# A change to a kernel

A Trainium2 kernel in raw Bass. Each change is traced through the code before it is run; then its result is given, and at the end why.

## The inputs

From the reference program:

~~~python
D_MODEL = 1024
BATCH = 1
SEQ = 512
DEPTH = 1
HEAD_DIM = 64
D_MIX = D_MODEL
N_FOX = (3 * D_MIX // 8) // HEAD_DIM
N_MOBA = (3 * D_MIX // 8) // HEAD_DIM
D_FOX = N_FOX * HEAD_DIM
D_MOBA = N_MOBA * HEAD_DIM
D_LRU = D_MIX - D_FOX - D_MOBA
LRU_GROUP = HEAD_DIM
N_LRU_GROUPS = D_LRU // LRU_GROUP
N_OUT_HEADS = D_MIX // HEAD_DIM
Q_BLOCK = 128
MOBA_BLOCK = 256
MOBA_TOPK = 3
MOBA_Q_CHUNK = 64
CONV_WIDTH = 4
LRU_C = 8.0
D_FF = -(-8 * D_MODEL // (3 * 256)) * 256
ALPHA = (2 * DEPTH) ** 0.25
BETA = (8 * DEPTH) ** -0.25
LN_EPS = 1e-5
RMS_EPS = 1e-6
NEG = -1e30
IN_SIZES = [D_FOX, D_FOX, D_FOX, N_FOX,
            D_MOBA, D_MOBA, D_MOBA,
            D_LRU, D_LRU]
N_IN = sum(IN_SIZES)
IN_SPLITS = [int(s) for s in np.cumsum(IN_SIZES)[:-1]]
kernel_name = "hymba_fox_moba_rglru_deepnorm"
~~~

The reference program's inputs, by name, type and shape:

~~~text
x: float32 [1, 512, 1024]
w_in: float32 [1, 1024, 2822]
b_fgate: float32 [1, 6]
conv_w: float32 [1, 4, 256]
conv_b: float32 [1, 256]
w_rgate: float32 [1, 4, 64, 64]
b_rgate: float32 [1, 256]
w_igate: float32 [1, 4, 64, 64]
b_igate: float32 [1, 256]
lru_lambda: float32 [1, 256]
out_norm_g: float32 [1, 1024]
w_out: float32 [1, 1024, 1024]
ln1_g: float32 [1, 1024]
ln1_b: float32 [1, 1024]
w_ffn_gate: float32 [1, 1024, 2816]
w_ffn_up: float32 [1, 1024, 2816]
w_ffn_down: float32 [1, 2816, 1024]
ln2_g: float32 [1, 1024]
ln2_b: float32 [1, 1024]
~~~

## The kernel

This version passes the check below. Parts that the changes do not touch are left out, as marked.

~~~python
import math
from contextlib import ExitStack
import concourse.bass as bass
from concourse import mybir
def hymba_layer(nc, x, w_in, b_fgate, conv_w, conv_b, w_rgate, b_rgate, w_igate, b_igate, lru_lambda,
                out_norm_g, w_out, ln1_g, ln1_b, w_ffn_gate, w_ffn_up, w_ffn_down, ln2_g, ln2_b, out):
    F32 = mybir.dt.float32
    F32R = mybir.dt.float32r
    ALU = mybir.AluOpType
    ACT = mybir.ActivationFunctionType
    P = 128
    _, S, D = x.shape
    DC = D // P
    ST = S // P
    NFOX = b_fgate.shape[1]
    DH = w_rgate.shape[2]
    DLRU = conv_b.shape[1]
    DFOX = NFOX * DH
    DMOBA = D - DLRU - DFOX
    F = w_ffn_gate.shape[2]
    FT = F // P
    CW = conv_w.shape[1]
    H2 = S
    PAIRS = (DFOX + DMOBA) // P
    FOXP = DFOX // P
    MOBAP = DMOBA // P
    LT = DLRU // P
    YT = D // P
    ALPHA = 2 ** 0.25
    SCALE = 1.0 / math.sqrt(DH)
    BIG = 1e30
    LRU_C = 8.0
    LN_EPS = 1e-5
    RMS_EPS = 1e-6
    BN = 512
    C_FQ, C_FK, C_FV, C_FF = 0, DFOX, 2 * DFOX, 3 * DFOX
    C_MQ = C_FF + NFOX
    C_MK = C_MQ + DMOBA
    C_MV = C_MK + DMOBA
    C_LX = C_MV + DMOBA
    C_LG = C_LX + DLRU
    U_FF = 2 * LT
    U_QKV = U_FF + 1
    U_OUT = U_QKV + 3 * PAIRS
    U_FFN = U_OUT + YT
    U_DOWN = U_FFN + 2 * FT
    SLOTS = 4
# ... lines 48 to 54 left out
    NORMS = YT
# ... lines 56 to 58 left out
    common = ctx.enter_context(ExitStack())
    def sb(stack, name, shape, dt=F32):
        return stack.enter_context(nc.sbuf_tensor(name, shape, dt))
    def sem(name):
        return ctx.enter_context(nc.semaphore(name))
    raw = sb(common, "raw", [P, SLOTS, D])
    w_hi = sb(common, "w_hi", [P, SLOTS, D], F32R)
    w_lo = sb(common, "w_lo", [P, SLOTS, D], F32R)
    a_hi = sb(common, "a_hi", [P, DC, S], F32R)
    a_lo = sb(common, "a_lo", [P, DC, S], F32R)
    x_nat = sb(common, "x_nat", [P, ST, D])
    gb = sb(common, "gb", [P, 2, D])
    ident = sb(common, "ident", [P, P])
    stats = sb(common, "stats", [P, 2, D // BN, 6])
    mv = sb(common, "mv", [P, 2, 2])
    eps = sb(common, "eps", [P, 2])
    rstd_ln = sb(common, "rstd_ln", [P, 2])
    mix = ExitStack()
    q_hi = sb(mix, "q_hi", [P, 2, S], F32R)
    q_lo = sb(mix, "q_lo", [P, 2, S], F32R)
    k_hi = sb(mix, "k_hi", [P, 2, S], F32R)
# ... lines 80 to 109 left out
    PT_STRIDE = S - P
    PT_COLS = (ST - 1) * PT_STRIDE + S
# ... lines 112 to 125 left out
    def fg(k):
        return gb[0:NFOX, k // 2, k % 2 * S:(k % 2 + 1) * S] if k < 4 else yn[0:NFOX, YT + 3 - k, :]
    psum = ctx.enter_context(nc.psum_tensor("psum", [P, 8, H2], F32))
    B_SCORE, B_TRANS, B_OUT = 2, 4, 6
# ... lines 130 to 141 left out
    w_hi_done = sem("w_hi_done")
    w_lo_done = sem("w_lo_done")
    unit_used = sem("unit_used")
# ... lines 145 to 184 left out
    rows_mixed = sem("rows_mixed")
    sum_done = sem("sum_done")
    x1_done = sem("x1_done")
    x1_tr = sem("x1_tr")
    x1_hi_done = sem("x1_hi_done")
    x1_lo_done = sem("x1_lo_done")
# ... lines 191 to 197 left out
    var_done = sem("var_done")
    var_log = sem("var_log")
    rstd_ln_done = sem("rstd_ln_done")
    out_ready = sem("out_ready")
    out_stored = [sem("out_stored0"), sem("out_stored1")]
    rows_down = sem("rows_down")
    dve_step = sem("dve_step")
# ... lines 205 to 208 left out
    out_v = out[0].rearrange("(t p) d -> p t d", p=P)
    def f32(ap):
        return ap.bitcast(F32)
    def unit(u):
        return u % SLOTS
    def score_no(p, i, h):
        return (p * ST + i) * 2 + h + 1
    def by_key(buf, h, i):
        row = buf[:, h, i * P:(i + 1) * P]
        return bass.AP(row.tensor, row.offset, [row.ap[0], [PT_STRIDE, i + 1], [1, P]])
    def blocks(bank, n):
        return psum[:, bank, 0:n * P].rearrange("p (j c) -> p j c", c=P)
    def heads(part):
        return vv[:, :, :, part * DH:(part + 1) * DH]
    def v_blocks():
        return psum[:, B_TRANS, :].rearrange("p (t h c) -> p t h c", t=ST, h=2)
    def wait_y(eng, n):
        if n < LT:
            eng.wait_ge(lru_done, n + 1)
        else:
            eng.wait_ge(half_added, 2 * (n - LT) + 2)
    R_CONV, R_CONVB, R_BR = 0, CW * LT, (CW + 1) * LT
    R_BI, R_LAM, R_G = R_BR + LT, R_BR + 2 * LT, R_BR + 3 * LT
    NPAR = R_G + YT
    PAR_DMAS = 7
    DOWN_TURNS = (FT - 6) // 4
    ATANH = [1.0 / (2 * n + 1) for n in range(1, 9)]
    block = ctx.enter_context(nc.Block())
    @block.sync
    def _(sp):
        def load(u, dst, src):
            if u >= SLOTS:
                sp.wait_ge(w_lo_done, u - SLOTS + 1)
            sp.dma_start(dst, src).then_inc(raw_in[unit(u)], 16)
        def by_chunk(u):
            return raw[:, unit(u), :].rearrange("p (c n) -> p c n", c=DC)
        W = D // ST
        for g in range(ST):
            sp.dma_start(x_nat[:, :, g * W:(g + 1) * W], x_v[:, :, g * W:(g + 1) * W]).then_inc(x_in[g], 16)
            if g == 0:
                load(0, by_chunk(0), w_in_v[:, :, proj_col[0]:proj_col[0] + P])
        for u in range(1, U_OUT):
            load(u, by_chunk(u), w_in_v[:, :, proj_col[u]:proj_col[u] + P])
        sp.wait_ge(fox_ready, 4)
        for i, v in enumerate((ln1_g, ln1_b)):
            sp.dma_start(gb[:, i, :], v[0].partition_broadcast(P)).then_inc(gb_in, 16)
        for n, m in enumerate(out_tiles):
            load(U_OUT + n, raw[:, unit(U_OUT + n), :], w_out[0, m * P:(m + 1) * P, :])
        with sp.Fori(0, FT // 2) as it:
            for k in range(4):
                u = U_FFN + k
                sp.wait_ge(w_lo_done, it * 4 + (u - SLOTS + 1))
                sp.dma_start(by_chunk(u), (gate_v, up_v)[k % 2][:, :, bass.ds(it * (2 * P) + (k // 2) * P, P)])\
                  .then_inc(raw_in[unit(u)], 16)
        for i, v in enumerate((ln2_g, ln2_b)):
            sp.wait_ge(x1_done, ST)
            sp.dma_start(gb[:, i, :], v[0].partition_broadcast(P)).then_inc(gb_in, 16)
        for f in range(FT):
            load(U_DOWN + f, raw[:, unit(U_DOWN + f), :], w_ffn_down[0, f * P:(f + 1) * P, :])
        for s in range(ST):
            sp.wait_ge(out_ready, s + 1)
            sp.dma_start(out_v[:, s, :], z[:, s % 2, :]).then_inc(out_stored[s % 2], 16)
        for b in range(2):
            sp.wait_ge(out_stored[b], 16 * (ST // 2))
    @block.gpsimd
    def _(pool):
        steps = [0]
        def settle(ins):
            steps[0] += 1
            ins.then_inc(pool_step, 1)
            pool.wait_ge(pool_step, steps[0])
        settle(nc.gpsimd.memset(ident[:, :], 0.0))
        nc.gpsimd.affine_select(out=ident[:, :], in_=ident[:, :], compare_op=ALU.not_equal, fill=1.0, base=0,
                                pattern=[[-1, P]], channel_multiplier=1).then_inc(ident_made, 1)
        settle(nc.gpsimd.memset(gate_w[:, :, :], 0.0))
        for g, w in enumerate((w_rgate, w_igate)):
            for t in range(LT):
                for b in range(2):
                    pool.dma_start(gate_w[b * DH:(b + 1) * DH, g * LT + t, b * DH:(b + 1) * DH],
                                   w[0, 2 * t + b, :, :]).then_inc(gate_in, 16)
        nc.gpsimd.memset(xb[:, :, 0:CW - 1], 0.0).then_inc(pad_made, 1)
        settle(nc.gpsimd.memset(eps[:, 0:1], RMS_EPS))
        settle(nc.gpsimd.memset(eps[:, 1:2], LN_EPS))
# ... lines 292 to 308 left out
        def add_times(dst, a, c, b):
            settle(nc.gpsimd.tensor_scalar(fg(0), a, c, None, ALU.add))
            settle(nc.gpsimd.tensor_tensor(dst, fg(0), b, ALU.mult))
        pool.wait_ge(logexp_done, 4)
        pool.wait_ge(ff_read, 1)
        settle(nc.gpsimd.tensor_scalar(fg(3), fg(1), 8.0 / 49, -24.0 / 49, ALU.mult, ALU.add))
        for _ in range(3):
# ... lines 316 to 323 left out
        settle(nc.gpsimd.tensor_scalar(fg(5), fg(5), 2.0, None, ALU.mult))
        nc.gpsimd.tensor_tensor(fg(0), fg(5), fg(2), ALU.add).then_inc(forget_log, 1)
        pool.wait_ge(forget_sum, 1)
        f_hi = f32(fox_k[0:NFOX, :])
        nc.gpsimd.tensor_copy(fox_k[0:NFOX, :], fg(1)).then_inc(fox_ready, 1)
        nc.gpsimd.tensor_copy(fox_g[64:64 + NFOX, :], fg(1)).then_inc(fox_ready, 1)
        pool.wait_ge(fox_ready, 2)
        nc.gpsimd.tensor_tensor(fox_k[32:32 + NFOX, :], fg(1), f_hi, ALU.subtract).then_inc(fox_ready, 1)
        nc.gpsimd.tensor_tensor(fox_g[96:96 + NFOX, :], fg(1), f_hi, ALU.subtract).then_inc(fox_ready, 1)
        pool.wait_ge(fox_ready, 4)
        for p in range(MOBAP, PAIRS):
            pool.wait_ge(scores, score_no(p - 1, ST - 1, 1))
            for h in range(2):
                head = 2 * (p - MOBAP) + h
                nc.gpsimd.tensor_scalar(fox_q[:, h, :], f32(fox_g[:, :]), onehot[:, head:head + 1], None, ALU.mult)\
                  .then_inc(fox_q_done, 1)
    @block.scalar
    def _(act):
        for src, r, n in ((conv_w[0].rearrange("j (t p) -> (j t) p", p=P), R_CONV, CW * LT),
                          (conv_b[0].rearrange("(t p) -> t p", p=P), R_CONVB, LT),
# ... lines 344 to 348 left out
        act.dma_start(bf[:, :], b_fgate[0].rearrange("(h a) -> h a", a=1)).then_inc(par_in, 16)
        def split_w(u, turn=0):
            act.wait_ge(raw_in[unit(u)], turn * 16 + 16 * (u // SLOTS + 1))
            if u >= SLOTS:
                act.wait_ge(unit_used, turn * 4 + (u - SLOTS + 1))
            nc.scalar.activation(w_hi[:, unit(u), :], raw[:, unit(u), :], ACT.Copy).then_inc(w_hi_done, 1)
        for c in range(DC):
            if c == 2:
                split_w(0)
            act.wait_ge(x_tr, c + 1)
            nc.scalar.activation(a_hi[:, c, :], psum[:, 2 + c % 6, :], ACT.Copy).then_inc(x_hi_done, 1)
        split_w(1)
        for t in range(LT):
            split_w(t + 2)
            act.wait_ge(unit_used, t + 1)
            nc.scalar.activation(xb[:, t, CW - 1:], psum[:, t % 2, :], ACT.Copy).then_inc(xb_done, 1)
        for t in range(LT):
            split_w(LT + t + 2)
            act.wait_ge(unit_used, LT + t + 1)
            nc.scalar.activation(lg[:, t, :], psum[:, (LT + t) % 2, :], ACT.Gelu_apprx_tanh).then_inc(gelu_done, 1)
        act.wait_ge(gates_mm, 1)
# ... lines 370 to 390 left out
        def q_high(p, u):
            act.wait_ge(unit_used, u + 1)
            nc.scalar.activation(q_hi[:, p % 2, :], psum[:, u % 2, :], ACT.Copy, scale=-SCALE).then_inc(q_hi_done, 1)
        def k_high(p, u):
            act.wait_ge(unit_used, u + 1)
            nc.scalar.activation(k_hi[:, p % 2, :], psum[:, u % 2, :], ACT.Copy).then_inc(k_hi_done, 1)
        def v_copy(p, u):
            act.wait_ge(unit_used, u + 1)
            if p >= 1:
                act.wait_ge(v_tr, p)
            nc.scalar.activation(vT[:, :], psum[:, u % 2, :], ACT.Copy).then_inc(vT_done, 1)
        def square(n):
            wait_y(act, n)
            if n >= 1:
                act.wait_ge(ms_mm, n)
            nc.scalar.activation(sq[:, :], yraw[:, n % 2, :], ACT.Square).then_inc(sq_done, 1)
# ... lines 407 to 413 left out
        def rstd_rows(n, s):
            k = n * ST + s
            act.wait_ge(var_done, k + 1)
            r = rstd_ln[:, s % 2:s % 2 + 1]
            nc.scalar.activation(r, mv[:, s % 2, 1:2], ACT.Ln, bias=eps[:, 1:2]).then_inc(var_log, 1)
            act.wait_ge(var_log, k + 1)
            nc.scalar.activation(r, r, ACT.Exp, scale=-0.5).then_inc(rstd_ln_done, 1)
        def y_high(n):
            act.wait_ge(yn_done, n + 1)
            act.wait_ge(unit_used, U_OUT)
            nc.scalar.activation(a_hi[:, n, :], yn[:, n, :], ACT.Copy).then_inc(y_hi_done, 1)
        def exponentials(p, i):
            for h in range(2):
                n = score_no(p, i, h)
                act.wait_ge(masked, n)
                if n > 4:
                    act.wait_ge(p_tr, n - 4)
                nc.scalar.activation(prob[:, i % 2, h, 0:(i + 1) * P], smask[:, h, 0:(i + 1) * P], ACT.Exp, scale=-1.0,
                                     bias=nmax[:, h:h + 1], accum_out=rsum[:, h:h + 1]).then_inc(exps, 1)
        def transposed_hi(p, i):
            for h in range(2):
                act.wait_ge(p_tr, score_no(p, i, h))
                if i == 0 and p >= 1:
                    act.wait_ge(pv_done, 2 * (p - 1) + h + 1)
                nc.scalar.activation(by_key(pt_hi, h, i), blocks(B_TRANS + h, i + 1), ACT.Copy).then_inc(pt_hi_done, 1)
        def attend(p, u):
            more = p + 1 < PAIRS
            if not more:
                y_high(0)
            act.wait_ge(v_tr, p + 1)
            if p >= 1:
                act.wait_ge(pv_done, 2 * p)
            nc.scalar.activation(heads(0), v_blocks(), ACT.Copy).then_inc(v_hi_done, 1)
            exponentials(p, 0)
            split_w(u + 2)
            exponentials(p, 1)
            if not more:
                y_high(1)
            transposed_hi(p, 0)
            if p == 0:
                square(0)
                act.wait_ge(consts_made, 1)
                rms(0)
            square(p + 1)
            if more:
                q_high(p + 1, u)
            else:
                y_high(2)
            exponentials(p, 2)
            transposed_hi(p, 1)
            rms(p + 1)
            split_w(u + 3)
            exponentials(p, 3)
            transposed_hi(p, 2)
            if more:
                k_high(p + 1, u + 1)
                split_w(u + 4)
            else:
                y_high(3)
            transposed_hi(p, 3)
            if more:
                v_copy(p + 1, u + 2)
            for h in range(2):
                act.wait_ge(pv_done, 2 * p + h + 1)
                if 2 * p + h >= 1:
                    act.wait_ge(half_added, 2 * p + h)
                nc.scalar.activation(otmp[:, :], psum[DH:P, B_OUT + h, :], ACT.Copy).then_inc(o_copied, 1)
        q_high(0, U_QKV)
        act.wait_ge(root_arg, 1)
# ... lines 483 to 487 left out
        v_copy(0, U_QKV + 2)
        for p in range(PAIRS):
            attend(p, U_QKV + 3 * (p + 1))
        for n in range(LT + 2, NORMS - 1):
            y_high(n)
        square(NORMS - 1)
        rms(NORMS - 1)
        y_high(NORMS - 1)
        for n in range(SLOTS, YT):
            split_w(U_OUT + n)
        def x1_high(s):
            act.wait_ge(x1_tr, s + 1)
            nc.scalar.activation(a_hi[:, :, s * P:(s + 1) * P],
                                 psum[:, 2 * s:2 * s + 2, :].rearrange("p b (c n) -> p (b c) n", n=P),
                                 ACT.Copy).then_inc(x1_hi_done, 1)
        rstd_rows(0, 0)
        for s in range(1, ST - 1):
            rstd_rows(0, s)
            x1_high(s - 1)
        split_w(U_FFN)
        split_w(U_FFN + 1)
        rstd_rows(0, ST - 1)
        x1_high(ST - 2)
        x1_high(ST - 1)
        def ffn_turn(it):
            for f in range(2):
                for k in range(2):
                    split_w(U_FFN + 2 + 2 * f + k, it)
                act.wait_ge(unit_used, it * 4 + (U_FFN + 2 * f + 1))
                if it is not first:
                    act.wait_ge(hid_done, it * 2 + (f - 1))
                nc.scalar.activation(silu[:, f, :], psum[:, 2 * f, :], ACT.Silu).then_inc(silu_done, 1)
        first = 0
        ffn_turn(first)
        with act.Fori(1, FT // 2) as it:
            ffn_turn(it)
        def split_h(f, turn=0):
            if f >= SLOTS:
                act.wait_ge(unit_used, turn * 4 + (U_DOWN + f - SLOTS + 1))
            act.wait_ge(hid_done, turn * 4 + (f + 1))
            nc.scalar.activation(h_hi[:, f % SLOTS, :], hid[:, bass.ds(turn * (4 * S) + f * S, S)], ACT.Copy)\
              .then_inc(h_hi_done, 1)
# ... lines 530 to 541 left out
        nc.scalar.preload_act_table_set("natural_log_exp_and_others")
        for s in range(ST):
            rstd_rows(1, s)
    @block.vector
    def _(dve):
        steps = [0]
        def step(ins):
            steps[0] += 1
            ins.then_inc(dve_step, 1)
        def settled():
            dve.wait_ge(dve_step, steps[0])
        def split_w(u, turn=0):
            dve.wait_ge(w_hi_done, turn * 4 + (u + 1))
            nc.vector.tensor_tensor(w_lo[:, unit(u), :], raw[:, unit(u), :], f32(w_hi[:, unit(u), :]), ALU.subtract)\
              .then_inc(w_lo_done, 1)
        def log_sigmoid(t):
            step(nc.vector.tensor_scalar(t(3), t(1), 2.0, None, ALU.add))
# ... lines 559 to 574 left out
        def q_low(p, u):
            dve.wait_ge(q_hi_done, p + 1)
            nc.vector.scalar_tensor_tensor(q_lo[:, p % 2, :], psum[:, u % 2, :], -SCALE, f32(q_hi[:, p % 2, :]),
                                           ALU.mult, ALU.subtract).then_inc(q_lo_done, 1)
        def k_low(p, u):
            dve.wait_ge(k_hi_done, p + 1)
            nc.vector.tensor_tensor(k_lo[:, p % 2, :], psum[:, u % 2, :], f32(k_hi[:, p % 2, :]), ALU.subtract)\
              .then_inc(k_lo_done, 1)
# ... lines 583 to 596 left out
            def tap(j):
                n = R_CONV + j * LT + t
                return xb[:, t, j:j + S], par[:, n:n + 1]
# ... lines 600 to 642 left out
        def norm(n):
            dve.wait_ge(rstd_done, n + 1)
            g = R_G + y_tile[n]
            nc.vector.scalar_tensor_tensor(yn[:, n, :], yraw[:, n % 2, :], par[:, g:g + 1], rstd[:, :],
                                           ALU.mult, ALU.mult).then_inc(yn_done, 1)
        def y_low(n):
            dve.wait_ge(y_hi_done, n + 1)
            nc.vector.tensor_tensor(a_lo[:, n, :], yn[:, n, :], f32(a_hi[:, n, :]), ALU.subtract).then_inc(y_lo_done, 1)
        def mask_scores(p, i):
            w = (i + 1) * P
            for h in range(2):
                n = score_no(p, i, h)
                dve.wait_ge(scores, n)
                if n > 2:
                    dve.wait_ge(exps, n - 2)
                nc.vector.tensor_tensor_reduce(out=smask[:, h, 0:w], in0=psum[:, B_SCORE + h, 0:w], in1=mask[:, S - w:S],
                                               scale=1.0, scalar=BIG, op0=ALU.add, op1=ALU.min,
                                               accum_out=nmax[:, h:h + 1]).then_inc(masked, 1)
        def normalise(p, i):
            for h in range(2):
                dve.wait_ge(exps, score_no(p, i, h))
                step(nc.vector.reciprocal(rinv[:, h:h + 1], rsum[:, h:h + 1]))
            for h in range(2):
                settled()
                row = prob[:, i % 2, h, 0:(i + 1) * P]
                nc.vector.tensor_scalar(row, row, rinv[:, h:h + 1], None, ALU.mult).then_inc(probs, 1)
        def transposed_lo(p, i):
            for h in range(2):
                dve.wait_ge(pt_hi_done, score_no(p, i, h))
                nc.vector.tensor_tensor(by_key(pt_lo, h, i), blocks(B_TRANS + h, i + 1), f32(by_key(pt_hi, h, i)),
                                        ALU.subtract).then_inc(pt_lo_done, 1)
        def attend(p, u):
            more = p + 1 < PAIRS
            if not more:
                y_low(0)
            mask_scores(p, 0)
            dve.wait_ge(v_hi_done, p + 1)
            nc.vector.tensor_tensor(heads(1), v_blocks(), f32(heads(0)), ALU.subtract).then_inc(v_lo_done, 1)
            normalise(p, 0)
            mask_scores(p, 1)
            split_w(u + 2)
            normalise(p, 1)
            transposed_lo(p, 0)
            if p == 0:
                norm(0)
            if p == MOBAP - 1:
                dve.wait_ge(forget_log, 1)
                nc.vector.tensor_tensor_scan(fg(1), f32(fox_g[0:NFOX, :]), fg(0), 0.0, ALU.mult, ALU.add)\
                  .then_inc(forget_sum, 1)
            if not more:
                y_low(1)
            mask_scores(p, 2)
            if more:
                q_low(p + 1, u)
            else:
                y_low(2)
            transposed_lo(p, 1)
            normalise(p, 2)
            mask_scores(p, 3)
            norm(p + 1)
            split_w(u + 3)
            normalise(p, 3)
            transposed_lo(p, 2)
            if more:
                k_low(p + 1, u + 1)
                split_w(u + 4)
            else:
                y_low(3)
            transposed_lo(p, 3)
            for h in range(2):
                dve.wait_ge(o_copied, 2 * p + h + 1)
                nc.vector.tensor_tensor(yraw[h * DH:(h + 1) * DH, (p + LT) % 2, :], psum[0:DH, B_OUT + h, :],
                                        otmp[:, :], ALU.add).then_inc(half_added, 1)
        split_w(U_QKV + 4)
        dve.wait_ge(consts_made, 1)
        for p in range(PAIRS):
            attend(p, U_QKV + 3 * (p + 1))
        for n in range(LT + 2, NORMS - 1):
            y_low(n)
        norm(NORMS - 1)
        y_low(NORMS - 1)
        for n in range(SLOTS, YT):
            split_w(U_OUT + n)
        def layer_norm(n, s, dst, done):
            zs, m = z[:, s % 2, :], mv[:, s % 2, :]
            step(nc.vector.scalar_tensor_tensor(zs.rearrange("p (b n) -> p b n", b=2), x_nat[:, s, :].rearrange("p (b n) -> p b n", b=2),
                                                ALPHA, psum[:, 2 * s:2 * s + 2, :], ALU.mult, ALU.add))
            settled()
            for b in range(D // BN):
                step(nc.vector.bn_stats(stats[:, s % 2, b, :], zs[:, b * BN:(b + 1) * BN]))
            settled()
            nc.vector.bn_aggr(m, stats[:, s % 2, :, :].rearrange("p b k -> p (b k)")).then_inc(var_done, 1)
            dve.wait_ge(rstd_ln_done, n * ST + s + 1)
            r = rstd_ln[:, s % 2:s % 2 + 1]
            step(nc.vector.tensor_scalar(zs, zs, m[:, 0:1], r, ALU.subtract, ALU.mult))
            settled()
            step(nc.vector.tensor_tensor(zs, zs, gb[:, 0, :], ALU.mult))
            settled()
            nc.vector.tensor_tensor(dst, zs, gb[:, 1, :], ALU.add).then_inc(done, 1)
        def x1_low(s):
            dve.wait_ge(x1_hi_done, s + 1)
            cols = a_hi[:, :, s * P:(s + 1) * P]
            nc.vector.tensor_tensor(a_lo[:, :, s * P:(s + 1) * P],
                                    psum[:, 2 * s:2 * s + 2, :].rearrange("p b (c n) -> p (b c) n", n=P),
                                    f32(cols), ALU.subtract).then_inc(x1_lo_done, 1)
        dve.wait_ge(gb_in, 32)
        for s in range(ST):
            if s < ST - 1:
                dve.wait_ge(rows_mixed, s + 1)
            else:
                dve.wait_ge(unit_used, U_FFN)
            layer_norm(0, s, x_nat[:, s, :], x1_done)
            if s >= 1:
                x1_low(s - 1)
            if s == ST - 2:
                split_w(U_FFN)
                split_w(U_FFN + 1)
        x1_low(ST - 1)
        def ffn_turn(it):
            for f in range(2):
                for k in range(2):
                    split_w(U_FFN + 2 + 2 * f + k, it)
                dve.wait_ge(silu_done, it * 2 + (f + 1))
                dve.wait_ge(unit_used, it * 4 + (U_FFN + 2 * f + 2))
                nc.vector.tensor_tensor(hid[:, bass.ds(it * (2 * S) + f * S, S)], psum[:, 2 * f + 1, :], silu[:, f, :],
                                        ALU.mult).then_inc(hid_done, 1)
        ffn_turn(0)
        with dve.Fori(1, FT // 2) as it:
            ffn_turn(it)
        def split_h(f, turn=0):
            dve.wait_ge(h_hi_done, turn * 4 + (f + 1))
            nc.vector.tensor_tensor(h_lo[:, f % SLOTS, :], hid[:, bass.ds(turn * (4 * S) + f * S, S)],
                                    f32(h_hi[:, f % SLOTS, :]), ALU.subtract).then_inc(h_lo_done, 1)
        split_h(0)
        split_h(1)
# ... lines 778 to 786 left out
            split_h(f)
        dve.wait_ge(gb_in, 64)
        for s in range(ST):
            dve.wait_ge(rows_down, s + 1)
            if s >= 2:
                dve.wait_ge(out_stored[s % 2], 16 * (s // 2))
            layer_norm(1, s, z[:, s % 2, :], out_ready)
    @block.tensor
    def _(pe):
        def three(dst, s_hi, s_lo, m_hi, m_lo, start, stop):
            nc.tensor.matmul(dst, s_hi, m_hi, start=start, stop=False)
            nc.tensor.matmul(dst, s_hi, m_lo, start=False, stop=False)
            return nc.tensor.matmul(dst, s_lo, m_hi, start=False, stop=stop)
        def unit_ready(u, turn=0):
            pe.wait_ge(w_lo_done, turn * 4 + (u + 1))
        def chunk(dst, u, c):
            cols = slice(c * P, (c + 1) * P)
            return three(dst, w_hi[:, unit(u), cols], w_lo[:, unit(u), cols], a_hi[:, c, :], a_lo[:, c, :],
                         c == 0, c == DC - 1)
        def bank_free(u):
            v = u - 2
            if 0 <= v < LT:
                pe.wait_ge(xb_done, v + 1)
            elif LT <= v < 2 * LT:
                pe.wait_ge(gelu_done, v - LT + 1)
            elif v == U_FF:
                pe.wait_ge(ff_read, 1)
            elif v > U_FF:
                p, k = divmod(v - U_QKV, 3)
                pe.wait_ge((q_lo_done, k_lo_done, vT_done)[k], p + 1)
        def project(u, quarter):
# ... lines 818 to 824 left out
            if quarter == 3:
                last.then_inc(unit_used, 1)
        def gates():
            pe.wait_ge(conv_done, LT)
            pe.wait_ge(gate_in, 16 * 4 * LT)
            for g in range(2):
                for t in range(LT):
                    last = nc.tensor.matmul(psum[:, 2 + g * LT + t, :], gate_w[:, g * LT + t, :], xc[:, t, :],
                                            start=True, stop=True)
            last.then_inc(gates_mm, 1)
        def mean_square(n):
            pe.wait_ge(sq_done, n + 1)
            if n >= 1:
                pe.wait_ge(ms_read, n)
            nc.tensor.matmul(psum[:, B_OUT, :], blockmean[:, :], sq[:, :], start=True, stop=True).then_inc(ms_mm, 1)
        def transpose_v(p):
            pe.wait_ge(vT_done, p + 1)
            if p >= 1:
                pe.wait_ge(pt_lo_done, score_no(p - 1, ST - 1, 0))
            for t in range(ST):
                last = nc.tensor.transpose(psum[:, B_TRANS, t * P:(t + 1) * P], vT[:, t * P:(t + 1) * P], ident[:, :])
            last.then_inc(v_tr, 1)
        def score(p, i):
            w = (i + 1) * P
            if i == 0:
                pe.wait_ge(q_lo_done, p + 1)
                pe.wait_ge(k_lo_done, p + 1)
            for h in range(2):
                n = score_no(p, i, h)
                if n > 2:
                    pe.wait_ge(masked, n - 2)
                dst = psum[:, B_SCORE + h, 0:w]
                rows = slice(h * DH, (h + 1) * DH)
                cols = slice(i * P, (i + 1) * P)
                fox = p >= MOBAP
                if fox:
                    pe.wait_ge(fox_q_done, 2 * (p - MOBAP) + h + 1)
                    nc.tensor.matmul(dst, fox_q[:, h, cols], fox_k[:, 0:w], start=True, stop=False)
                b = p % 2
                three(dst, q_hi[rows, b, cols], q_lo[rows, b, cols], k_hi[rows, b, 0:w], k_lo[rows, b, 0:w],
                      not fox, True).then_inc(scores, 1)
        def transpose_p(p, i):
            for h in range(2):
                n = score_no(p, i, h)
                pe.wait_ge(probs, n)
                if n > 2:
                    pe.wait_ge(pt_lo_done, n - 2)
                if i == 0 and h == 0:
                    pe.wait_ge(v_lo_done, p + 1)
                for j in range(i + 1):
                    last = nc.tensor.transpose(psum[:, B_TRANS + h, j * P:(j + 1) * P],
                                               prob[:, i % 2, h, j * P:(j + 1) * P], ident[:, :])
                last.then_inc(p_tr, 1)
        def values(p, h):
            pe.wait_ge(pt_lo_done, score_no(p, ST - 1, h))
# ... lines 880 to 882 left out
            for j in range(ST):
                cols = slice(j * PT_STRIDE + j * P, j * PT_STRIDE + S)
                for buf in (pt_hi, pt_lo):
                    last = nc.tensor.matmul(psum[:, B_OUT + h, j * P:S], vv[:, j, h, :], buf[:, h, cols],
                                            start=(j == 0 and buf is pt_hi), stop=(j == ST - 1 and buf is pt_lo))
            last.then_inc(pv_done, 1)
        def rows_times(s, a_parts, w_slot, first, last_one, only=None):
            hi, lo = (a[:, s * P:(s + 1) * P] for a in a_parts)
            steps = [(hi, w_hi, 0), (hi, w_hi, 1), (hi, w_lo, 0), (hi, w_lo, 1), (lo, w_hi, 0), (lo, w_hi, 1)]
            for k in (only if only is not None else range(6)):
                a, w, half = steps[k]
                last = nc.tensor.matmul(psum[:, 2 * s + half, :], a, w[:, w_slot, half * S:(half + 1) * S],
                                        start=first and k < 2, stop=last_one and k >= 4)
            return last
        def mix_rows(s, n, only=None):
            if s == 0 or n >= SLOTS:
                unit_ready(U_OUT + n)
                pe.wait_ge(y_lo_done, n + 1)
            return rows_times(s, (a_hi[:, n, :], a_lo[:, n, :]), unit(U_OUT + n), n == 0, n == YT - 1, only)
        def attend(p, beside):
            take = iter(beside)
            def piece(n=1):
                for _ in range(n):
                    next(take)()
            piece()
            transpose_v(p)
            score(p, 0)
            piece()
            score(p, 1)
            piece()
            transpose_p(p, 0)
            piece()
            if p == 0:
                mean_square(0)
            score(p, 2)
            piece()
            transpose_p(p, 1)
            mean_square(p + 1)
            piece()
            score(p, 3)
            transpose_p(p, 2)
            piece(3)
            transpose_p(p, 3)
            piece()
            values(p, 0)
            piece()
            values(p, 1)
            piece()
        pe.wait_ge(ident_made, 1)
        for c in range(DC):
            pe.wait_ge(x_in[c * ST // DC], 16)
            if c >= 6:
                pe.wait_ge(x_lo_done, c - 5)
            for t in range(ST):
                last = nc.tensor.transpose(psum[:, 2 + c % 6, t * P:(t + 1) * P], x_nat[:, t, c * P:(c + 1) * P],
                                           ident[:, :])
            last.then_inc(x_tr, 1)
        for u in range(U_FF):
            for quarter in range(4):
                project(u, quarter)
            if u == 0:
                pe.wait_ge(par_in, 16 * PAR_DMAS)
                pe.wait_ge(x_lo_done, DC)
                nc.tensor.transpose(psum[:, 7, 0:NPAR], par_rows[0:NPAR, :], ident[0:NPAR, 0:NPAR]).then_inc(par_tr, 1)
            if u == U_FF - 2:
# ... lines 948 to 952 left out
        for p in range(PAIRS):
# ... lines 954 to 958 left out
            attend(p, beside)
        pe.wait_ge(masked, score_no(PAIRS - 1, ST - 1, 1))
        for n in range(SLOTS):
            mix_rows(1, n)
        mean_square(NORMS - 1)
        pe.wait_ge(pt_lo_done, score_no(PAIRS - 1, ST - 1, 1))
        for n in range(SLOTS):
            mix_rows(2, n)
        pe.wait_ge(ms_read, NORMS)
        for n in range(SLOTS):
            mix_rows(3, n).then_inc(unit_used, 1)
        def transpose_x1(s):
            pe.wait_ge(x1_done, s + 1)
            for c in range(DC):
                last = nc.tensor.transpose(psum[:, 2 * s + c // 4, (c % 4) * P:(c % 4 + 1) * P],
                                           x_nat[:, s, c * P:(c + 1) * P], ident[:, :])
            last.then_inc(x1_tr, 1)
        for s in range(ST):
            for n in range(SLOTS, YT):
                last = mix_rows(s, n)
                if s == ST - 1:
                    last.then_inc(unit_used, 1)
            if s < ST - 1:
                last.then_inc(rows_mixed, 1)
            if s >= 1:
                transpose_x1(s - 1)
        transpose_x1(ST - 1)
        pe.wait_ge(x1_lo_done, ST)
        def ffn_turn(it):
            for k in range(4):
                unit_ready(U_FFN + k, it)
                if it is not first:
                    pe.wait_ge((silu_done, hid_done)[k % 2], it * 2 + (k // 2 - 1))
                for c in range(DC):
                    last = chunk(psum[:, k, :], U_FFN + k, c)
                last.then_inc(unit_used, 1)
        first = 0
        ffn_turn(first)
        with pe.Fori(1, FT // 2) as it:
            ffn_turn(it)
        pe.wait_ge(silu_done, FT)
        pe.wait_ge(hid_done, FT)
        def down(f, s, turn=0):
            return rows_times(s, (h_hi[:, f % SLOTS, :], h_lo[:, f % SLOTS, :]), unit(U_DOWN + f),
                              f == 0, f == FT - 1)
        def down_ready(f, turn=0):
            unit_ready(U_DOWN + f, turn)
            pe.wait_ge(h_lo_done, turn * 4 + (f + 1))
        for f in range(2):
            down_ready(f)
            for s in range(ST):
                last = down(f, s)
            last.then_inc(unit_used, 1)
        with pe.Fori(0, DOWN_TURNS) as it:
            for f in range(2, 6):
                down_ready(f, it)
                for s in range(ST):
                    last = down(f, s)
                last.then_inc(unit_used, 1)
        for s in range(ST):
            for f in range(FT - 4, FT):
                if s == 0:
                    down_ready(f)
                last = down(f, s)
            last.then_inc(rows_down, 1)
    ctx.close()
_INS = ['x', 'w_in', 'b_fgate', 'conv_w', 'conv_b', 'w_rgate', 'b_rgate', 'w_igate', 'b_igate', 'lru_lambda',
        'out_norm_g', 'w_out', 'ln1_g', 'ln1_b', 'w_ffn_gate', 'w_ffn_up', 'w_ffn_down', 'ln2_g', 'ln2_b']
def kernel(**inputs):
# ... lines 1028 to 1032 left out
    for name in _INS:
        a = np.ascontiguousarray(inputs[name])
        arrays[f"in_{name}_dram"] = a
        args.append(nc.dram_tensor(f"in_{name}_dram", a.shape, mybir.dt.from_np(a.dtype), kind="ExternalInput").ap())
    shape = np.shape(inputs['x'])
    args.append(nc.dram_tensor("out_0_dram", shape, mybir.dt.float32, kind="ExternalOutput").ap())
# ... lines 1039 to 1042 left out
~~~

## The check

Each version is built for the chip and then run in the instruction-level simulator with its race detector on. The run must end, and the outputs must be finite and agree with the reference within bounds. A version can fail by a data race, a semaphore race, a deadlock, NaN or inf, wrong values, a read of memory that it has not written, or a refusal by the build. The simulator fills memory that was never written with NaN and refuses most reads of bytes that still belong to an earlier tile. The race detector takes semaphore waits and drains, with what follows from them, as order. Queue order serves between TensorE's matmuls and transposes, except in the row-tile case below; on another engine it does not order a compute instruction's write after an earlier compute instruction's read, whatever the distance. It also counts as data races, when nothing orders them, two engines on one PSUM bank and 32-partition quadrant, reads included; two matmuls from different row tiles of one tiling mode into one bank and quadrant; and two Pool instructions in which different Q7 cores both read or both write the same 16 partitions, the cores being counted from each operand's start partition. A wait on an engine's compute instruction covers its earlier compute instructions. Most reads of SBUF or PSUM bytes last written under another tensor's name are refused, padding included.

## Change 1, to the kernel above

~~~diff
--- before.py
+++ after.py
@@ -73,6 +73,7 @@
     mv = sb(common, "mv", [P, 2, 2])
     eps = sb(common, "eps", [P, 2])
     rstd_ln = sb(common, "rstd_ln", [P, 2])
+    root_t = sb(common, "root_t", [P, 2, 4])
     mix = ExitStack()
     q_hi = sb(mix, "q_hi", [P, 2, S], F32R)
     q_lo = sb(mix, "q_lo", [P, 2, S], F32R)
@@ -218,6 +219,8 @@
         return bass.AP(row.tensor, row.offset, [row.ap[0], [PT_STRIDE, i + 1], [1, P]])
     def blocks(bank, n):
         return psum[:, bank, 0:n * P].rearrange("p (j c) -> p j c", c=P)
+    def x1_blocks(s, b):
+        return psum[:, 2 * s + b, :].rearrange("p (c n) -> p c n", n=P)
     def heads(part):
         return vv[:, :, :, part * DH:(part + 1) * DH]
     def v_blocks():
@@ -261,15 +264,17 @@
                 sp.dma_start(by_chunk(u), (gate_v, up_v)[k % 2][:, :, bass.ds(it * (2 * P) + (k // 2) * P, P)])\
                   .then_inc(raw_in[unit(u)], 16)
         for i, v in enumerate((ln2_g, ln2_b)):
-            sp.wait_ge(x1_done, ST)
+            sp.wait_ge(x1_done, 2 * ST)
             sp.dma_start(gb[:, i, :], v[0].partition_broadcast(P)).then_inc(gb_in, 16)
         for f in range(FT):
             load(U_DOWN + f, raw[:, unit(U_DOWN + f), :], w_ffn_down[0, f * P:(f + 1) * P, :])
         for s in range(ST):
-            sp.wait_ge(out_ready, s + 1)
-            sp.dma_start(out_v[:, s, :], z[:, s % 2, :]).then_inc(out_stored[s % 2], 16)
+            for b in range(2 if s < ST - 1 else 1):
+                cols = slice(b * BN, (b + 1) * BN)
+                sp.wait_ge(out_ready, 2 * s + b + 1)
+                sp.dma_start(out_v[:, s, cols], z[:, s % 2, cols]).then_inc(out_stored[s % 2], 16)
         for b in range(2):
-            sp.wait_ge(out_stored[b], 16 * (ST // 2))
+            sp.wait_ge(out_stored[b], 32 * (ST // 2))
     @block.gpsimd
     def _(pool):
         steps = [0]
@@ -337,6 +342,10 @@
                 head = 2 * (p - MOBAP) + h
                 nc.gpsimd.tensor_scalar(fox_q[:, h, :], f32(fox_g[:, :]), onehot[:, head:head + 1], None, ALU.mult)\
                   .then_inc(fox_q_done, 1)
+        for u in range(U_FFN, U_FFN + 2):
+            pool.wait_ge(w_hi_done, u + 1)
+            nc.gpsimd.tensor_tensor(w_lo[:, unit(u), :], raw[:, unit(u), :], f32(w_hi[:, unit(u), :]), ALU.subtract)\
+              .then_inc(w_lo_done, 1)
     @block.scalar
     def _(act):
         for src, r, n in ((conv_w[0].rearrange("j (t p) -> (j t) p", p=P), R_CONV, CW * LT),
@@ -496,18 +505,18 @@
         for n in range(SLOTS, YT):
             split_w(U_OUT + n)
         def x1_high(s):
-            act.wait_ge(x1_tr, s + 1)
-            nc.scalar.activation(a_hi[:, :, s * P:(s + 1) * P],
-                                 psum[:, 2 * s:2 * s + 2, :].rearrange("p b (c n) -> p (b c) n", n=P),
-                                 ACT.Copy).then_inc(x1_hi_done, 1)
+            for b in range(2):
+                act.wait_ge(x1_tr, 2 * s + b + 1)
+                nc.scalar.activation(a_hi[:, 4 * b:4 * b + 4, s * P:(s + 1) * P], x1_blocks(s, b), ACT.Copy)\
+                  .then_inc(x1_hi_done, 1)
         rstd_rows(0, 0)
         for s in range(1, ST - 1):
             rstd_rows(0, s)
             x1_high(s - 1)
         split_w(U_FFN)
         split_w(U_FFN + 1)
+        x1_high(ST - 2)
         rstd_rows(0, ST - 1)
-        x1_high(ST - 2)
         x1_high(ST - 1)
         def ffn_turn(it):
             for f in range(2):
@@ -542,14 +551,17 @@
         nc.scalar.preload_act_table_set("natural_log_exp_and_others")
         for s in range(ST):
             rstd_rows(1, s)
+        act.wait_ge(out_ready, 2 * ST)
+        act.dma_start(out_v[:, ST - 1, BN:], z[:, (ST - 1) % 2, BN:]).then_inc(out_stored[(ST - 1) % 2], 16)
     @block.vector
     def _(dve):
         steps = [0]
         def step(ins):
             steps[0] += 1
             ins.then_inc(dve_step, 1)
-        def settled():
-            dve.wait_ge(dve_step, steps[0])
+            return steps[0]
+        def settled(n=None):
+            dve.wait_ge(dve_step, n or steps[0])
         def split_w(u, turn=0):
             dve.wait_ge(w_hi_done, turn * 4 + (u + 1))
             nc.vector.tensor_tensor(w_lo[:, unit(u), :], raw[:, unit(u), :], f32(w_hi[:, unit(u), :]), ALU.subtract)\
@@ -723,41 +735,49 @@
         y_low(NORMS - 1)
         for n in range(SLOTS, YT):
             split_w(U_OUT + n)
-        def layer_norm(n, s, dst, done):
-            zs, m = z[:, s % 2, :], mv[:, s % 2, :]
-            step(nc.vector.scalar_tensor_tensor(zs.rearrange("p (b n) -> p b n", b=2), x_nat[:, s, :].rearrange("p (b n) -> p b n", b=2),
-                                                ALPHA, psum[:, 2 * s:2 * s + 2, :], ALU.mult, ALU.add))
-            settled()
-            for b in range(D // BN):
-                step(nc.vector.bn_stats(stats[:, s % 2, b, :], zs[:, b * BN:(b + 1) * BN]))
+        def layer_norm(n, s, dst, summed, done, between=None):
+            k = n * ST + s
+            m = mv[:, s % 2, :]
+            var, root, t = m[:, 1:2], rstd_ln[:, s % 2:s % 2 + 1], root_t[:, s % 2, :]
+            half = [slice(b * BN, (b + 1) * BN) for b in range(2)]
+            zs = [z[:, s % 2, half[b]] for b in range(2)]
+            for b in range(2):
+                dve.wait_ge(summed, 2 * s + b + 1)
+                settled(step(nc.vector.scalar_tensor_tensor(zs[b], x_nat[:, s, half[b]], ALPHA, psum[:, 2 * s + b, :],
+                                                            ALU.mult, ALU.add)))
+                step(nc.vector.bn_stats(stats[:, s % 2, b, :], zs[b]))
             settled()
             nc.vector.bn_aggr(m, stats[:, s % 2, :, :].rearrange("p b k -> p (b k)")).then_inc(var_done, 1)
-            dve.wait_ge(rstd_ln_done, n * ST + s + 1)
-            r = rstd_ln[:, s % 2:s % 2 + 1]
-            step(nc.vector.tensor_scalar(zs, zs, m[:, 0:1], r, ALU.subtract, ALU.mult))
-            settled()
-            step(nc.vector.tensor_tensor(zs, zs, gb[:, 0, :], ALU.mult))
-            settled()
-            nc.vector.tensor_tensor(dst, zs, gb[:, 1, :], ALU.add).then_inc(done, 1)
+            dve.wait_ge(var_done, k + 1)
+            step(nc.vector.tensor_scalar(t[:, 0:1], var, LN_EPS, None, ALU.add))
+            scaled = [step(nc.vector.scalar_tensor_tensor(zs[0], zs[0], m[:, 0:1], gb[:, 0, half[0]],
+                                                          ALU.subtract, ALU.mult))]
+            dve.wait_ge(rstd_ln_done, k + 1)
+            a = step(nc.vector.scalar_tensor_tensor(t[:, 1:2], t[:, 0:1], root, root, ALU.mult, ALU.mult))
+            if between and s == ST - 1:
+                between()
+            scaled.append(step(nc.vector.scalar_tensor_tensor(zs[1], zs[1], m[:, 0:1], gb[:, 0, half[1]],
+                                                              ALU.subtract, ALU.mult)))
+            settled(a)
+            settled(step(nc.vector.tensor_scalar(t[:, 2:3], t[:, 1:2], -0.5, 1.5, ALU.mult, ALU.add)))
+            settled(step(nc.vector.tensor_tensor(t[:, 3:4], t[:, 2:3], root, ALU.mult)))
+            for b in range(2):
+                settled(scaled[b])
+                nc.vector.scalar_tensor_tensor(dst[:, half[b]], zs[b], t[:, 3:4], gb[:, 1, half[b]],
+                                               ALU.mult, ALU.add).then_inc(done, 1)
+            if between and s < ST - 1:
+                between()
         def x1_low(s):
-            dve.wait_ge(x1_hi_done, s + 1)
-            cols = a_hi[:, :, s * P:(s + 1) * P]
-            nc.vector.tensor_tensor(a_lo[:, :, s * P:(s + 1) * P],
-                                    psum[:, 2 * s:2 * s + 2, :].rearrange("p b (c n) -> p (b c) n", n=P),
-                                    f32(cols), ALU.subtract).then_inc(x1_lo_done, 1)
+            for b in range(2):
+                dve.wait_ge(x1_hi_done, 2 * s + b + 1)
+                cols = slice(s * P, (s + 1) * P)
+                nc.vector.tensor_tensor(a_lo[:, 4 * b:4 * b + 4, cols], x1_blocks(s, b),
+                                        f32(a_hi[:, 4 * b:4 * b + 4, cols]), ALU.subtract).then_inc(x1_lo_done, 1)
         dve.wait_ge(gb_in, 32)
         for s in range(ST):
-            if s < ST - 1:
-                dve.wait_ge(rows_mixed, s + 1)
-            else:
-                dve.wait_ge(unit_used, U_FFN)
-            layer_norm(0, s, x_nat[:, s, :], x1_done)
-            if s >= 1:
-                x1_low(s - 1)
-            if s == ST - 2:
-                split_w(U_FFN)
-                split_w(U_FFN + 1)
+            layer_norm(0, s, x_nat[:, s, :], rows_mixed, x1_done, (lambda: x1_low(s - 1)) if s >= 1 else None)
         x1_low(ST - 1)
+        dve.wait_ge(w_lo_done, U_FFN + 2)
         def ffn_turn(it):
             for f in range(2):
                 for k in range(2):
@@ -787,10 +807,9 @@
             split_h(f)
         dve.wait_ge(gb_in, 64)
         for s in range(ST):
-            dve.wait_ge(rows_down, s + 1)
             if s >= 2:
-                dve.wait_ge(out_stored[s % 2], 16 * (s // 2))
-            layer_norm(1, s, z[:, s % 2, :], out_ready)
+                dve.wait_ge(out_stored[s % 2], 32 * (s // 2))
+            layer_norm(1, s, z[:, s % 2, :], rows_down, out_ready)
     @block.tensor
     def _(pe):
         def three(dst, s_hi, s_lo, m_hi, m_lo, start, stop):
@@ -799,9 +818,9 @@
             return nc.tensor.matmul(dst, s_lo, m_hi, start=False, stop=stop)
         def unit_ready(u, turn=0):
             pe.wait_ge(w_lo_done, turn * 4 + (u + 1))
-        def chunk(dst, u, c):
+        def chunk(dst, u, c, rows=slice(0, S)):
             cols = slice(c * P, (c + 1) * P)
-            return three(dst, w_hi[:, unit(u), cols], w_lo[:, unit(u), cols], a_hi[:, c, :], a_lo[:, c, :],
+            return three(dst, w_hi[:, unit(u), cols], w_lo[:, unit(u), cols], a_hi[:, c, rows], a_lo[:, c, rows],
                          c == 0, c == DC - 1)
         def bank_free(u):
             v = u - 2
@@ -894,6 +913,7 @@
                 last = nc.tensor.matmul(psum[:, 2 * s + half, :], a, w[:, w_slot, half * S:(half + 1) * S],
                                         start=first and k < 2, stop=last_one and k >= 4)
             return last
+        HALF = [(0, 2, 4), (1, 3, 5)]
         def mix_rows(s, n, only=None):
             if s == 0 or n >= SLOTS:
                 unit_ready(U_OUT + n)
@@ -968,24 +988,37 @@
         for n in range(SLOTS):
             mix_rows(3, n).then_inc(unit_used, 1)
         def transpose_x1(s):
-            pe.wait_ge(x1_done, s + 1)
             for c in range(DC):
+                if c % 4 == 0:
+                    pe.wait_ge(x1_done, 2 * s + c // 4 + 1)
                 last = nc.tensor.transpose(psum[:, 2 * s + c // 4, (c % 4) * P:(c % 4 + 1) * P],
                                            x_nat[:, s, c * P:(c + 1) * P], ident[:, :])
-            last.then_inc(x1_tr, 1)
+                if c % 4 == 3:
+                    last.then_inc(x1_tr, 1)
+                elif c == 0 and s == ST - 2:
+                    last.then_inc(unit_used, 1)
         for s in range(ST):
-            for n in range(SLOTS, YT):
-                last = mix_rows(s, n)
-                if s == ST - 1:
-                    last.then_inc(unit_used, 1)
-            if s < ST - 1:
+            for b in range(2):
+                for n in range(SLOTS, YT):
+                    last = mix_rows(s, n, HALF[b])
+                    if s == ST - 1 and b == 1 and n < YT - 1:
+                        last.then_inc(unit_used, 1)
                 last.then_inc(rows_mixed, 1)
             if s >= 1:
                 transpose_x1(s - 1)
-        transpose_x1(ST - 1)
-        pe.wait_ge(x1_lo_done, ST)
-        def ffn_turn(it):
-            for k in range(4):
+        for rows in range(2):
+            for k in range(2):
+                pe.wait_ge(x1_lo_done, 4 * (rows + 1))
+                unit_ready(U_FFN + k)
+                for c in range(DC):
+                    last = chunk(psum[:, k, rows * (S // 2):(rows + 1) * (S // 2)], U_FFN + k, c,
+                                 slice(rows * (S // 2), (rows + 1) * (S // 2)))
+                if rows == 1:
+                    last.then_inc(unit_used, 1)
+            if rows == 0:
+                transpose_x1(ST - 1)
+        def ffn_turn(it, units=range(4)):
+            for k in units:
                 unit_ready(U_FFN + k, it)
                 if it is not first:
                     pe.wait_ge((silu_done, hid_done)[k % 2], it * 2 + (k // 2 - 1))
@@ -993,14 +1026,14 @@
                     last = chunk(psum[:, k, :], U_FFN + k, c)
                 last.then_inc(unit_used, 1)
         first = 0
-        ffn_turn(first)
+        ffn_turn(first, range(2, 4))
         with pe.Fori(1, FT // 2) as it:
             ffn_turn(it)
         pe.wait_ge(silu_done, FT)
         pe.wait_ge(hid_done, FT)
-        def down(f, s, turn=0):
+        def down(f, s, only=None):
             return rows_times(s, (h_hi[:, f % SLOTS, :], h_lo[:, f % SLOTS, :]), unit(U_DOWN + f),
-                              f == 0, f == FT - 1)
+                              f == 0, f == FT - 1, only)
         def down_ready(f, turn=0):
             unit_ready(U_DOWN + f, turn)
             pe.wait_ge(h_lo_done, turn * 4 + (f + 1))
@@ -1016,11 +1049,12 @@
                     last = down(f, s)
                 last.then_inc(unit_used, 1)
         for s in range(ST):
-            for f in range(FT - 4, FT):
-                if s == 0:
-                    down_ready(f)
-                last = down(f, s)
-            last.then_inc(rows_down, 1)
+            for b in range(2):
+                for f in range(FT - 4, FT):
+                    if s == 0 and b == 0:
+                        down_ready(f)
+                    last = down(f, s, HALF[b])
+                last.then_inc(rows_down, 1)
     ctx.close()
 _INS = ['x', 'w_in', 'b_fgate', 'conv_w', 'conv_b', 'w_rgate', 'b_rgate', 'w_igate', 'b_igate', 'lru_lambda',
         'out_norm_g', 'w_out', 'ln1_g', 'ln1_b', 'w_ffn_gate', 'w_ffn_up', 'w_ffn_down', 'ln2_g', 'ln2_b']
~~~

### Trace

1. The diff, hunk by hunk.
   - New SBUF `root_t` [P,2,4], 32 bytes per partition, and a view `x1_blocks(s,b)` of bank 2s+b.
   - sync: `x1_done` target 2*ST; output stored in halves; final `out_stored` target 32*(ST//2).
   - gpsimd: w_lo for units U_FFN and U_FFN+1, incrementing `w_lo_done`.
   - scalar: `x1_high` per half; `x1_high(ST-2)` before `rstd_rows(0, ST-1)`; last half-row store.
   - vector: `layer_norm` rewritten with a Newton step in `root_t`; `x1_low` per half; two `split_w` calls dropped; a wait `w_lo_done >= U_FFN + 2`.
   - tensor: mixing by `HALF`, transposes per half, first two FFN units in two column halves, `rows_down` per half.

2. Constants: LT=2, PAIRS=6, U_FF=4, U_QKV=5, U_OUT=23, U_FFN=31, FT=22, U_DOWN=75, ST=4, YT=8.

3. Can Pool and Vector increments of `w_lo_done` mix? Vector raises it to 31 with unit 30. Pool waits `w_hi_done` 32, which needs ScalarE's `split_w(31)`, which waits `unit_used` >= 28. PE reaches 27 with `mix_rows(3, n)` for n<4, and 28 at s=3, b=1, n=4. That follows `unit_ready(30)` in the s=0 pass, hence `w_lo_done` >= 31. Vector's next increment follows its wait for 33. The increments are therefore ordered.

4. Does Pool overwrite live w_lo? Unit 31 uses slot 3, last read for unit 27. The 28th `unit_used` is on the last HALF[1] matmul of n=4, so all reads precede it. Unit 32 uses slot 0 with 29. Pool operands are all SBUF; it already writes the float32r `fox_k` by subtraction. The raw slot's next load, it=1, k=0, waits `w_lo_done` 32, which is Pool's own increment.

5. The `unit_used` count: s=3, b=1 adds for n=4,5,6, giving 30. The n=7 matmul carries `rows_mixed`. The 31st sits on transpose c=0 of `transpose_x1(2)`, issued afterwards on PE. ScalarE's `split_w(34)` waits 31, after unit 30's reads. The row-1 loop then gives 32 and 33, as Silu (32) and the product (33) require.

6. Is there a cycle around s=3? PE mixes s=3 (`rows_mixed` 7, 8), then transposes x1(2) on `x1_done` 5 and 6. Vector gets there by finishing s=2, which needs ScalarE's `rstd_rows(0,2)`, issued before the weight splits. ScalarE then does `x1_high(2)` on `x1_tr` 5 and 6, then `rstd_rows(0,3)`. Vector at s=3 waits `rstd_ln_done` 4, then calls `between()`, that is `x1_low(2)` on `x1_hi_done` 5 and 6. The lambda reads the current s. PE's rows=0 block waits `x1_lo_done` 4, already given by s=0 and 1, and Pool's units. Then `transpose_x1(3)` waits 7 and 8. No cycle appears.

7. PSUM. Mixing s=3 half 1 writes bank 7 while Vector reads bank 6, separate banks. Transposes into bank 2s+b follow `x1_done`, issued after Vector's sum reads. The rows=0 chunks write columns 0:256 of banks 0 and 1 after `x1_lo_done` 4. The rows=1 group starts with `start=True` in the same bank. By the Trainium skill's page on PSUM that clears bits over the bank but leaves data. The rows=0 group has finished by then, so its sums survive. Banks 2 and 3 follow `x1_lo_done` 8.

8. a_hi and a_lo: rows=0 reads columns 0:256 while ScalarE and Vector write columns 256:512, disjoint. `mix_rows(s)` reads column block s only, before x1(s) is transposed.

9. Stores: `out_stored[1]` gets 32 for s=1, then 16 from sync and 16 from scalar for s=3, total 64 = 32*2. Vector's wait at s=3 is 32, which only the s=1 stores can meet, since the s=3 stores follow that row. ScalarE waits `out_ready` 8 for its half. The gb reload waits `x1_done` 8, after the last gb read.

10. Values: t1 = (var+eps)·root², t2 = 1.5−0.5·t1, t3 = t2·root is one Newton step for the inverse root. (z−mean)·gamma·t3+beta equals the old formula. `HALF` covers the six steps once.

11. Now `layer_norm` line by line, for order on Vector. Each sum is closed by `settled(step(...))` before its `bn_stats`. A bare `settled()` precedes `bn_aggr`. `dve.wait_ge(var_done, k + 1)` covers m. Then comes `step(nc.vector.tensor_scalar(t[:, 0:1], var, LN_EPS, None, ALU.add))`, whose step number is not kept. Next is scaled[0], then `dve.wait_ge(rstd_ln_done, k + 1)`, then `a` reads `t[:, 0:1]`.

12. Does anything order that write before that read? `rstd_ln_done` is raised by ScalarE's Exp, which waits `var_log`, after an Ln that waited `var_done` k+1. That increment belongs to `bn_aggr`, which comes before the t[:, 0:1] write. So the wait says nothing about it: at s=0, `var_done` 1 and `rstd_ln_done` 1 can both be reached with the tensor_scalar unfinished. No `dve_step` wait lies between; the first later one, `settled(a)`, is after the read. At s=3 `between()` comes after `a`, so it does not help either.

13. Could queue order alone serve? The Trainium skill's VectorE page says the drain does not make a same-engine read-after-write safe. It adds that a semaphore or one intervening Vector op removed the measured staleness. Here scaled[0] intervenes, so silicon would probably read the right value. The check, however, takes semaphore waits and drains as order and, between compute instructions of one engine, gives queue order only to TensorE's matmuls and transposes, except in the row-tile case. Its remark on distance concerns a write after a read; whether an intervening op is accepted for a read after a write is not stated. The semaphore chain for this pair is missing on every row.

14. The rest of the chain: `settled(a)` covers t1, and t2 and t3 are settled individually. scaled[0] and scaled[1] are settled before the final ops. The next rewrite of t[:, 3:4], two rows later, follows waits on later Vector steps, which cover the earlier read. ScalarE rewrites `root` for row k+2 only after `var_done` k+3, after the reads.

15. Weighing: semaphore counts, banks, slots and values close. Left-out lines (kernel, log_sigmoid, project, rms, values) do not bear on the t[:, 0:1] pair. The one open item is the unordered t[:, 0:1] write and read on Vector, met first in `layer_norm(0, 0)`. The forecast is a data race there; the doubt is whether the intervening op counts as order.

Verdict before the run: it fails with a data race (chance of passing: 34 in 100).

### Result

The version failed with a data race.

~~~text
RaceCondition: Single-core race (core 0)
READ(root_t) without proper synchronization with prior op WRITE(root_t) which is DVE instruction #368, but this READ is only synchronized with DVE instructions through #367.
Prior Instruction I-1854 : DVE TensorScalarPtr wait:S[var_done]>=1 out=[dt.float32@root_t_set:[[8, 128], [1, 1]]] in=[dt.float32@mv_set+1:[[4, 128], [1, 1]], 0.00001] op0=AluOpType.add reverse0=False op1=AluOpType.bypass reverse1=False apply_transpose=False is_tensor_scalar_addr=False is_scalar_tensor_tensor=False is_tensor_tensor_scan=False negate_second_output=False  update:S[dve_step]++1
Current Instruction I-1857 : DVE TensorScalarPtr wait:S[rstd_ln_done]>=1 out=[dt.float32@root_t_set+1:[[8, 128], [1, 1]]] in=[dt.float32@root_t_set:[[8, 128], [1, 1]], dt.float32@rstd_ln_set:[[2, 128], [1, 1]], dt.float32@rstd_ln_set:[[2, 128], [1, 1]]] op0=AluOpType.mult reverse0=False op1=AluOpType.mult reverse1=False apply_transpose=False is_tensor_scalar_addr=False is_scalar_tensor_tensor=True is_tensor_tensor_scan=False negate_second_output=False  update:S[dve_step]++1
~~~

## Trying a fix

Step 12 found it: Vector instruction #368, `I-1854`, writes `t[:, 0:1]`; `I-1857`, the instruction numbered `a`, reads it in `layer_norm(0, 0)` with Vector order only through #367. Its `rstd_ln_done` wait reaches back to `bn_aggr`; a `dve_step` wait must cover the write.

~~~diff
--- before.py
+++ after.py
@@ -750,8 +750,9 @@
             nc.vector.bn_aggr(m, stats[:, s % 2, :, :].rearrange("p b k -> p (b k)")).then_inc(var_done, 1)
             dve.wait_ge(var_done, k + 1)
-            step(nc.vector.tensor_scalar(t[:, 0:1], var, LN_EPS, None, ALU.add))
+            added = step(nc.vector.tensor_scalar(t[:, 0:1], var, LN_EPS, None, ALU.add))
             scaled = [step(nc.vector.scalar_tensor_tensor(zs[0], zs[0], m[:, 0:1], gb[:, 0, half[0]],
                                                           ALU.subtract, ALU.mult))]
             dve.wait_ge(rstd_ln_done, k + 1)
+            settled(added)
             a = step(nc.vector.scalar_tensor_tensor(t[:, 1:2], t[:, 0:1], root, root, ALU.mult, ALU.mult))
             if between and s == ST - 1:
~~~

`settled(added)` waits for the step number of the `t[:, 0:1]` write, already issued, so all eight rows gain the order without a new increment, changed count or cycle. The other `root_t` pairs and both scaled halves are settled before use. The remaining risk is a later fault hidden by this one, in the reordered transposes, the Pool writes, the split FFN columns or the values; the recount finds none. Chance of passing: 87 in 100.

The patched version passed the check.

The run confirms that the missing order on `t[:, 0:1]` was the only fault the check finds; the patched version was not run on a chip. `settled(added)` is a true completion wait on the write itself, so it cures the fault. It gives up no part of the change, and `scaled[0]` may still be in flight when `a` issues. The same call just before `dve.wait_ge(rstd_ln_done, k + 1)` would also serve.

## Why change 1 failed

The deciding rule is the check's: between compute instructions of one engine it takes waits and drains as order and grants queue order only to TensorE's matmuls and transposes, except in the row-tile case. The run applies it to a read after a write with another Vector op between. Before the change, every dependent `step` in `layer_norm` was followed by a bare `settled()`, and the reciprocal root came straight from ScalarE, with no Vector op that wrote a small operand after `bn_aggr`.

Harm on a chip is not run and not settled. The Trainium skill's VectorE page says the drain does not make a same-engine read-after-write safe. It also reports that one intervening op removed the staleness in the cases it measured; here `scaled[0]` intervenes, but this pair of operands is not one of those cases.

The trace in hindsight. The forecast was right, and by the right cause. Steps 11 and 12 decided it, and both hold.

The failing run settles step 13's doubt: the detector does not accept an intervening Vector op as order for a read after a write. "silicon would probably read the right value" stays a guess, not run. The trace named no second fault, and the patched version's pass shows none that the check can find; its closing of counts, banks and slots agrees with that.

To carry over. When a chain of small dependent ops is added on VectorE, find for each read the wait that covers the very op that wrote it. A wait through another engine covers only the Vector instructions up to the latest increment that engine had waited on, itself or through the waits of further engines.
